# A change to a kernel

A Trainium2 kernel in raw Bass. Each change is traced through the code before it is run; then its result is given, and at the end why.

## The inputs

From the reference program:

~~~python
D_MODEL = 1024
BATCH = 1
SEQ = 128
DEPTH = 2
DEC_BATCH = 1
DEC_SEQ = 512
PAST_LEN = 128
GRID_W = 64
D_MIX = D_MODEL
SSD_WIDTH = D_MIX // 2
SSD_HEAD_DIM = 64
SSD_HEADS = SSD_WIDTH // SSD_HEAD_DIM
SSD_GROUPS = 2
SSD_STATE = 64
SSD_CONV = 5
SSD_CHUNK = 128
SSD_XBC = SSD_WIDTH + 2 * SSD_GROUPS * SSD_STATE
MLA_WIDTH = D_MIX - SSD_WIDTH
MLA_V_DIM = 64
MLA_HEADS = MLA_WIDTH // MLA_V_DIM
MLA_NOPE_DIM = 64
MLA_ROPE_DIM = 32
MLA_Q_RANK = 384
MLA_KV_RANK = 256
ROPE_THETA = 10000.0
Q_BLOCK = 128
D_FF = 2816
N_EXPERTS = 8
TOP_K = 2
D_FF_EXPERT = 1408
N_DENSE_LAYERS = (DEPTH + 1) // 2
N_MOE_LAYERS = DEPTH // 2
N_MOD = 6
EPS = 1e-6
IN_COLS = SSD_WIDTH + SSD_XBC + 2 * SSD_HEADS + MLA_Q_RANK + MLA_KV_RANK + MLA_ROPE_DIM
kernel_name = "hybrid_ssd_mla_prefix_diffusion_step"
~~~

The reference program's inputs, by name, type and shape:

~~~text
x_prompt: float32 [1, 128, 1024]
x_sample: float32 [1, 512, 1024]
cache_ckv: float32 [1, 2, 128, 256]
cache_krope: float32 [1, 2, 128, 32]
state_ssm: float32 [1, 2, 2, 8, 64, 64]
c: float32 [1, 1024]
c_ctx: float32 [1024]
w_mod: float32 [2, 1024, 6144]
b_mod: float32 [2, 6144]
norm_pre_mix: float32 [2, 1024]
norm_post_mix: float32 [2, 1024]
norm_pre_ffn: float32 [2, 1024]
norm_post_ffn: float32 [2, 1024]
w_in: float32 [2, 1024, 1968]
conv_w: float32 [2, 5, 768]
conv_b: float32 [2, 768]
dt_bias: float32 [2, 2, 8]
a_log: float32 [2, 2, 8]
d_skip: float32 [2, 8]
ssd_norm: float32 [2, 512]
q_norm: float32 [2, 384]
w_uq: float32 [2, 384, 768]
kv_norm: float32 [2, 256]
w_ukv: float32 [2, 256, 1024]
mla_norm: float32 [2, 512]
w_out: float32 [2, 1024, 1024]
ffn_w_gate: float32 [1, 1024, 2816]
ffn_w_up: float32 [1, 1024, 2816]
ffn_w_down: float32 [1, 2816, 1024]
moe_router: float32 [1, 1024, 8]
moe_w_gate: float32 [1, 8, 1024, 1408]
moe_w_up: float32 [1, 8, 1024, 1408]
moe_w_down: float32 [1, 8, 1408, 1024]
~~~

## The kernel

This version passes the check below. Parts that the changes do not touch are left out, as marked.

~~~python
import itertools
import math
from contextlib import ExitStack
import concourse.bass as bass
from concourse import mybir
F32 = mybir.dt.float32
F32R = mybir.dt.float32r
U32 = mybir.dt.uint32
ALU = mybir.AluOpType
ACT = mybir.ActivationFunctionType
AX_X = mybir.AxisListType.X
P = 128
D = 1024
KD = D // P
LAT = 512
CTX = 128
T = LAT + CTX
TB = T // P
LB = LAT // P
HT = T // 2
SEQ_OF = [0] * LB + [1]
SSDW, NH, HD, NG, NS = 512, 8, 64, 2, 64
# ... lines 23 to 26 left out
QR, KVR, ROPE, NOPE, VD = 384, 256, 32, 64, 64
# ... lines 28 to 35 left out
IN_COLS = C_KR + ROPE
# ... lines 37 to 39 left out
NE = 8
EPS = 1e-6
# ... lines 42 to 47 left out
class Signal:
    def __init__(self, nc, ctx, name):
        self.sem = ctx.enter_context(nc.semaphore(name))
        self.base = 0
        self.sent = 0
    def up(self, n=1):
        self.sent += n
        return self.sem, n
    def at(self, n):
        return self.sem, self.base + n
# ... lines 58 to 65 left out
        self.nc, self.io, self.ctx = nc, io, ctx
# ... lines 67 to 70 left out
        sb = self.sb
        self.psum = ctx.enter_context(nc.psum_tensor("psum", [P, 8, 512], F32))
        self.x = sb("x", [P, TB, D])
        self.ident = sb("ident", [P, P])
# ... lines 75 to 77 left out
        self.vectors = sb("vectors_sb", [P, VECTOR_COLS])
        self.silu_c = self.vectors[:, 0:2 * KD].rearrange("p (k s) -> p k s", k=KD)
        self.mod = sb("mod", [P, 2, NMOD * KD, 2])
        by_layer = self.vectors[:, 2 * KD:].rearrange("p (l c) -> p l c", l=2)
        views, at = {}, 0
# ... lines 83 to 90 left out
        self.gate_out = sb("gate_out", [P, 2, 2, KD, 2])
        self.stat = sb("stat", [P, TB])
        self.rstd = sb("rstd", [P, TB])
        self.eps = sb("eps", [P, 1])
    def sb(self, name, shape, dt=F32, ctx=None):
        return (ctx or self.ctx).enter_context(self.nc.sbuf_tensor(name, shape, dt))
    def placed(self, name, shape, dt, offset):
        return self.nc.alloc_sbuf_tensor_at(name, shape, dt, offset=offset)
    def sig(self, name):
        if name not in self.signals:
            if self.free:
                self.signals[name] = self.free.pop()
            else:
                self.made.append(name)
                again = self.made.count(name) - 1
                self.signals[name] = Signal(self.nc, self.ctx, f"{name}_{again}" if again else name)
        return self.signals[name]
# ... lines 108 to 120 left out
UNIT = 512
# ... lines 122 to 127 left out
    def __init__(self, p, units, bank, own, tag, ring, banks=1):
        self.p, self.units, self.bank, self.banks, self.ring = p, units, bank, banks, ring
# ... lines 130 to 133 left out
        self.landed = [p.sig(f"weights_landed{r}") for r in range(ring)]
# ... lines 135 to 148 left out
        bank = self.bank + n % self.banks
# ... lines 150 to 170 left out
        bank = self.bank + n % self.banks
# ... lines 172 to 184 left out
    def vectors(self, dve, link, l, which, kinds):
        p = self.p
        if self.units:
            dve.wait_ge(*self.taken.at(len(self.units)))
        if "scale" in kinds:
            scale = p.mod[:, l, (3 * which + 1) * KD:(3 * which + 2) * KD, :]
            link(dve, dve.scalar_tensor_tensor(
                out=p.scale_in[:, l, which], in0=scale, scalar=1.0,
                in1=p.gains[:, l, 2 * which].to_broadcast([P, KD, 2]), op0=ALU.add, op1=ALU.mult))
        if "gate" in kinds:
            gate = p.mod[:, l, (3 * which + 2) * KD:(3 * which + 3) * KD, :]
            link(dve, dve.tensor_tensor(p.gate_out[:, l, which], gate,
                                        p.gains[:, l, 2 * which + 1].to_broadcast([P, KD, 2]), ALU.mult))
# ... lines 198 to 209 left out
    squared, mean, root = p.sig("x_squared"), p.sig("x_mean"), p.sig("x_root")
    with ExitStack() as own:
        mod = Modulation(p, [(0, u) for u in range(2 * D // UNIT)], 0, own, "first", 8, banks=4)
# ... lines 213 to 216 left out
            def _(sp):
                sp.dma_start(p.vectors[:], io["vectors"]).then_inc(*vectors_in.up(16))
                mod.load(sp)
            @block.gpsimd
            def _(pool):
                link = chained(pool_chain)
                pool.memset(p.ident[:], 0.0)
                pool.memset(p.eps[:], EPS)
                pool.memset(p.ones[:], 1.0)
                pool.memset(p.tri[:], 1.0)
                link(pool, pool.memset(far[:], 0.0))
                pool.affine_select(out=p.ident[:], in_=p.ident[:], compare_op=ALU.not_equal, fill=1.0, base=0,
                                   pattern=[[-1, P]], channel_multiplier=1)
                for tile, fill in ((p.tri, 0.0), (far, FAR)):
                    pool.affine_select(out=tile[:, 0], in_=tile[:, 0], compare_op=ALU.is_ge, fill=fill, base=0,
                                       pattern=[[1, P]], channel_multiplier=-1)
                    last = pool.affine_select(out=tile[:, 1], in_=tile[:, 1], compare_op=ALU.is_ge, fill=fill, base=0,
                                              pattern=[[-1, P]], channel_multiplier=1)
                last.then_inc(*consts.up())
            @block.scalar
            def _(act):
                act.dma_start(p.x[:, 0:LB], io["x_sample"].rearrange("o (b p) d -> p (o b) d", p=P)).then_inc(*x_in.up(16))
                act.dma_start(p.x[:, LB], io["x_prompt"].rearrange("o p d -> p (o d)")).then_inc(*x_in.up(16))
                act.wait_ge(*vectors_in.at(16))
                act.activation(p.silu_c, p.silu_c, ACT.Silu).then_inc(*silu_done.up())
                for b in range(TB):
                    squares_of(p, act, b, junk[:], x_in.at(32), squared)
                root_of_means(p, act, mean, root)
            @block.tensor
            def _(pe):
                pe.wait_ge(*wide_ready.at(1))
                pe.wait_ge(*consts.at(1))
                for step in range(len(mod.steps)):
                    mod.on_tensor(pe, step)
            @block.vector
            def _(dve):
                link = chained(dve_c)
                link(dve, dve.memset(p.silu_wide[:], 0.0))
                dve.wait_ge(*consts.at(1))
                dve.tensor_copy(p.far_r[:], far[:])
                dve.tensor_copy(p.ident_r[:], p.ident[:])
                dve.wait_ge(*silu_done.at(1))
                dve.tensor_copy(p.silu_wide[:, :, 0:2], p.silu_c).then_inc(*wide_ready.up())
                for step in range(len(mod.steps)):
                    mod.on_vector(dve, step)
                    if step == 2 * UNIT_STEPS - 1:
                        deviations(p, dve, squared, mean, root)
                mod.vectors(dve, link, 0, 0, ("scale",))
    p.close_stage()
def stage_pre_norm(p, l, which, hT, split=None, weights=None):
    nc = p.nc
    dg, tr, ev, far_ev, hi_done, lo_done = (p.sig(n) for n in (
# ... lines 269 to 275 left out
                def _(sp):
                    for i in range(2):
                        weights.load(sp, i)
# ... lines 279 to 285 left out
            def _(act):
                for b in range(TB):
                    s = SEQ_OF[b]
                    act.wait_ge(*tr.at(b + 1))
                    if split and b >= 2:
                        act.wait_ge(*lo_done.at(b - 1))
                    for k in range(KD // 2, KD):
                        last = act.activation(home(b, k), turned(b, k), ACT.Identity, scale=p.scale_in[:, l, which, k, s:s + 1],
                                              bias=p.mod[:, l, 3 * which * KD + k, s:s + 1])
                    last.then_inc(*far_ev.up())
                    if split:
                        act.wait_ge(*far_ev.at(b + 1))
                        act.wait_ge(*ev.at(b + 1))
                        act.activation(of_block(split[0], b), hf[:, b % 2], ACT.Copy).then_inc(*hi_done.up())
                    if weights and b == 2:
                        weights.split_hi(act, 0)
            @block.tensor
            def _(pe):
                for b in range(TB):
                    pe.wait_ge(*dg.at(b + 1))
                    if b >= 4:
                        pe.wait_ge(*ev.at(b - 3))
                        pe.wait_ge(*far_ev.at(b - 3))
                    for k in range(KD):
                        last = pe.matmul(turned(b, k), p.x[:, b, k * P:(k + 1) * P], diagonal[:, b % 2],
                                         start=True, stop=True)
                    last.then_inc(*tr.up())
                if weights:
                    pe.wait_ge(*lo_done.at(3))
                    weights.begin_groups(pe, 2, split[0], split[1])
# ... lines 316 to 345 left out
class Norm:
    def __init__(self, p, l, which, h, split, junk, diagonal=None, scaled=None, rooms=None):
        self.p, self.l, self.which, self.split, self.junk, self.rooms = p, l, which, split, junk, rooms
        self.diagonal, self.scaled = diagonal, scaled
        self.closed = 0
        self.hi, self.lo = h[:, 0], h[:, 1]
# ... lines 352 to 363 left out
    def statistics(self, act, b, ready):
# ... lines 365 to 368 left out
        act.activation(p.rstd[:, b:b + 1], p.stat[:, b:b + 1], ACT.Sqrt, bias=p.eps[:],
                       scale=1.0 / D).then_inc(*self.root.up())
# ... lines 371 to 382 left out
    def scale(self, act, b):
# ... lines 384 to 388 left out
    def turn(self, pe, b, bank):
        pe.wait_ge(*self.spread_out.at(b + 1 - self.closed))
        for k in range(KD):
            cols = slice(k * P, (k + 1) * P)
            if self.scaled is None:
                last = pe.matmul(self.in_psum(bank, k), self.p.x[:, b, cols], self.diagonal[:, b % 2], start=True, stop=True)
            else:
                last = pe.transpose(self.in_psum(bank, k), self.scaled[:, cols], self.p.ident[:])
        last.then_inc(*self.turned.up())
# ... lines 398 to 405 left out
    def take_far(self, act, b, bank):
        p, l, s = self.p, self.l, SEQ_OF[b]
        act.wait_ge(*self.turned.at(b + 1 - self.closed))
        for k in range(KD // 2, KD):
            last = act.activation(self.home(b)[:, k], self.in_psum(bank, k), ACT.Identity,
                                  scale=p.scale_in[:, l, self.which, k, s:s + 1],
# ... lines 412 to 433 left out
class InWeights:
# ... lines 435 to 438 left out
    def __init__(self, p, l, raw_room, ctx):
        self.p, self.l = p, l
        self.raw = raw_room[:, 0:2 * KD * self.WIDEST].rearrange("p (r c) -> p r c", r=2)
        self.hi = p.sb(f"win_hi{l}", [P, 2, KD * self.WIDEST], F32R, ctx=ctx)
        self.lo = p.sb(f"win_lo{l}", [P, 2, KD * self.WIDEST], F32R, ctx=ctx)
        own = p.stream_signals
        self.landed, (self.hi_done, self.lo_done) = own[0:2], own[2:4]
        self.first_bank, self.begun = 0, 0
    def view(self, tile, i):
        lo, hi = self.PIECES[i]
# ... lines 449 to 451 left out
    def group(self, pe, bank, i, f, half, h_hi, h_lo, by_halves=False):
        p, hi, lo = self.p, self.by_block(self.hi, i), self.by_block(self.lo, i)
# ... lines 454 to 461 left out
    def begin_groups(self, pe, bank, h_hi, h_lo, half_lo=None):
# ... lines 463 to 470 left out
        lo, hi = self.PIECES[i]
# ... lines 472 to 475 left out
    def split_hi(self, act, i):
        act.wait_ge(*self.landed[i % 2].at(16 * (i // 2 + 1)))
        act.activation(self.view(self.hi, i), self.view(self.raw, i), ACT.Copy).then_inc(*self.hi_done.up())
    def split_lo(self, pool, i):
        pool.wait_ge(*self.hi_done.at(i + 1))
        pool.tensor_tensor(self.view(self.lo, i), self.view(self.raw, i), self.view(self.hi, i).bitcast(F32),
                           ALU.subtract).then_inc(*self.lo_done.up())
# ... lines 483 to 505 left out
            def _(sp):
                for i in pieces[2:]:
                    w.load(sp, i)
                for name in ("dt_bias", "a_log", "d_skip"):
                    row = io[name][l].rearrange("a b -> (a b)") if name != "d_skip" else io[name][l]
                    sp.dma_start(t[name][:], row.partition_broadcast(P)).then_inc(*small_ahead.up(16))
                for d in range(2):
                    for g in range(2):
                        sp.dma_start(t["stl"][:, d, :, g * NS:(g + 1) * NS],
                                     io["state_ssm"][0, l, d, 4 * g:4 * g + 4].rearrange(
                                         "(j h) q n -> (h q) j n", h=2)).then_inc(*state_ahead.up(16))
            @block.gpsimd
            def _(pool):
                pool.memset(pad[:, :, 0:2], 0.0)
                pool.memset(pad[:, :, 2 + LAT:6 + LAT], 0.0)
                pool.memset(pad[:, :, PADW - 2:PADW], 0.0).then_inc(*pads.up())
                for i in pieces[1:]:
                    w.split_lo(pool, i)
# ... lines 524 to 596 left out
def stage_ssd(p, l, t):
# ... lines 598 to 613 left out
    with ExitStack() as own:
        def sb(name, shape):
            return p.sb(f"ssd_{name}{l}", shape, ctx=own)
# ... lines 617 to 637 left out
        mod = Modulation(p, modulation_units(l)[0], 7, own, f"ssd{l}", 8)
# ... lines 639 to 648 left out
        with nc.Block() as block:
            @block.sync
            def _(sp):
                mod.load(sp)
                sp.dma_start(t["past"], io["cache_ckv"][0, l]).then_inc(*ahead_in.up(16))
                sp.dma_start(t["kvrow"], io["kv_norm"][l].partition_broadcast(P)).then_inc(*ahead_in.up(16))
                sp.dma_start(t["cos"], io["rope_cos"].rearrange("(b p) r -> p b r", p=P)).then_inc(*ahead_in.up(16))
                sp.dma_start(t["sin"], io["rope_sin"].rearrange("(b p) r -> p b r", p=P)).then_inc(*ahead_in.up(16))
                sp.wait_ge(*fin_out.at(1))
                for d in range(2):
                    for g in range(2):
                        sp.dma_start(io["new_ssm"][0, l, d, 4 * g:4 * g + 4].rearrange("(j h) q n -> (h q) j n", h=2),
                                     stl[:, d, :, g * NS:(g + 1) * NS]).then_inc(*fin_stored.up(16))
                sp.wait_ge(*fin_stored.at(64))
# ... lines 663 to 714 left out
            def _(pe):
# ... lines 716 to 720 left out
                for i, b in enumerate(turn_order):
# ... lines 722 to 725 left out
                    pe.transpose(p.psum[:, 5 + b // 4, (b % 4) * P:(b % 4 + 1) * P], xbc[:, 4, b * P:(b + 1) * P],
                                 p.ident[:]).then_inc(*turned.up())
# ... lines 728 to 807 left out
            def _(dve):
# ... lines 809 to 838 left out
                dve.tensor_tensor(te, cd, la, ALU.subtract).then_inc(*la_sb.up())
                dve.wait_ge(*lnd_ready.at(2))
                dve.tensor_tensor(by_block(bias[:]), natural(lnd), by_block(la), ALU.subtract).then_inc(*bias_ready.up())
# ... lines 842 to 858 left out
                def advance(n):
                    first = cdg[:, 0, n, :]
                    both = bass.AP(tensor=first.tensor, offset=first.offset,
# ... lines 862 to 886 left out
                for b in range(TB):
                    f, r = seg[:, b % 2, 0], seg[:, b % 2, 1]
                    if b == TB - 1:
                        dve.wait_ge(*squares.at(2 * TB))
                        stat = t["stat"]
                        dve.tensor_scalar(stat[:, 0], stat[:, 0], 1.0 / QR, EPS, ALU.mult, ALU.add)
                        dve.tensor_scalar(stat[:, 1], stat[:, 1], 1.0 / KVR, EPS, ALU.mult, ALU.add).then_inc(*lat_mean.up())
# ... lines 894 to 918 left out
                dve.reciprocal(t["rstd"][:], t["rstd"][:])
# ... lines 920 to 922 left out
def raw_out(t, i):
    if i == 2:
        return t["qkv_room"][:, 4 * D:4 * D + OUT_QUARTER]
    return t["room"][:, D + i % 3 * OUT_QUARTER:D + (i % 3 + 1) * OUT_QUARTER]
def load_out(p, sp, l, t, i):
    sp.dma_start(raw_out(t, i), p.io["w_out"][l, i]).then_inc(*p.sig(f"wo_landed{i}").up(16))
def stage_attention(p, l, t, slots=None):
    nc, io = p.nc, p.io
# ... lines 931 to 936 stand in the diff
        "at_probs_rest_out", "at_part_squares", "at_part_mean", "at_part_root"))
    kvn, krt_ready, lat_tr = p.sig("at_kvn"), p.sig("at_krt"), p.sig("at_lat_turned")
# ... lines 939 to 946 left out
    dve_c = p.sig("dve_chain")
    QF, VF = QR // P, KVR // P
# ... lines 949 to 954 stand in the diff
            cut[0] += n
            names = "abc"[0:len(shape)]
            return room[:, cut[0] - n:cut[0]].rearrange(f"p ({' '.join(names)}) -> p {' '.join(names)}",
                                                        **dict(zip(names, shape)))
        def rounded(name, at, shape):
            return p.placed(f"at_{name}{l}", [P, *shape], F32R, at)
# ... lines 961 to 999 left out
        mod = Modulation(p, modulation_units(l)[1], 7, own, f"at{l}", 6)
        PAIRS = NH // 2
        items = [(j, b, 2 * j + side) for j in range(PAIRS) for b in range(LB) for side in range(2)] + \
# ... lines 1003 to 1012 left out
        with nc.Block() as block:
            @block.sync
            def _(sp):
# ... lines 1016 to 1028 left out
                sp.wait_ge(*o_ps.at(PAIRS - 1))
# ... lines 1030 to 1035 left out
            def _(pool):
                pool.memset(krt[:], 0.0).then_inc(*zeroed.up())
                if slots:
                    pool.memset(zeros[:], 0.0).then_inc(*zeroed.up())
            @block.scalar
            def _(act):
                def keep_outputs(g):
                    act.wait_ge(*o_ps.at(g + 1))
                    if g >= 1:
                        act.wait_ge(*o_turned.at(g))
                    act.activation(oT[:], p.psum[:, 6], ACT.Copy).then_inc(*o_kept.up())
                def scale_queries(b):
                    act.activation(cq[:, b], cq[:, b], ACT.Copy, scale=rstd[:, 0, b:b + 1]).then_inc(*cqn.up())
                def high_latents(b):
# ... lines 1050 to 1053 left out
                    act.activation(cq_hi[:, QF - 1, b * P:(b + 1) * P], p.psum[:, bank, KVR:KVR + P], ACT.Copy,
                                   scale=gq[:, QF - 1:QF])
# ... lines 1056 to 1127 left out
                for n, (g, b, h) in enumerate(items):
# ... lines 1129 to 1133 left out
                    act.activation(prob[:, n % 2, 0:hi - lo].rearrange("p (a k) -> p a k", a=2),
                                   p.psum[:, 2 * (n % 2):2 * (n % 2) + 2, 0:w], ACT.Exp,
                                   bias=mx[:, n % (2 * NH), 1:2], scale=SCALE,
# ... lines 1137 to 1139 left out
                    if n in returns:
                        keep_outputs(returns[n])
# ... lines 1142 to 1150 stand in the diff
                    pe.wait_ge(*qt_ready.at(b + 1))
                    if b < 2:
# ... lines 1153 to 1155 left out
                    for h in range(NH):
                        first = h // 2 * 2 * QD + h % 2 * NOPE
                        last = pe.transpose(p.psum[:, 4 + 2 * (b % 2) + h // 4, (h % 4) * P:(h % 4 + 1) * P],
                                            qtok[:, b % 2, first:first + P], p.ident[:])
                    last.then_inc(*tr_ps.up())
                pe.wait_ge(*ahead_in.at(0))
                for k in range(VF):
                    last = pe.transpose(p.psum[:, 4, k * P:(k + 1) * P], past[:, k * P:(k + 1) * P], p.ident[:])
                last.then_inc(*lat_tr.up())
                def turn_latents(b):
# ... lines 1166 to 1174 left out
                    pe.transpose(p.psum[:, bank, VF * P:(VF + 1) * P], cq[:, b, (QF - 1) * P:QF * P],
                                 p.ident[:]).then_inc(*lat_tr.up())
# ... lines 1177 to 1224 left out
                for n in range(KB):
                    pe.wait_ge(*gm_ev.at(TB + PAIRS + n - 1))
                    if n < 2:
                        pe.wait_ge(*k_rest.at(PAIRS + n - 1))
# ... lines 1229 to 1234 left out
                pe.wait_ge(*gm_ev.at(TB + PAIRS + KB))
                pe.wait_ge(*kr_out.at(1))
                def scores(n):
# ... lines 1238 to 1242 left out
                    for part in range(2):
                        rows = rows_of[h % 2]
# ... lines 1245 to 1270 left out
                def context_outputs():
                    pe.wait_ge(*pt_ev.at(len(items)))
                    pe.wait_ge(*o_ev.at(PAIRS))
# ... lines 1274 to 1278 left out
                def turn_outputs(g):
                    pe.wait_ge(*o_kept.at(g + 1))
                    for i in range(4):
                        last = pe.transpose(p.psum[:, 6, i * P:(i + 1) * P], oT[:, i * P:(i + 1) * P], p.ident[:])
# ... lines 1283 to 1285 left out
                for n in range(len(items)):
                    if n + 2 < len(items):
# ... lines 1288 to 1291 left out
                    if n in returns:
                        turn_outputs(returns[n])
# ... lines 1294 to 1300 stand in the diff
                def rotate(u, b, lead):
                    def over(ap):
# ... lines 1303 to 1336 left out
                def low_queries(k):
                    dve.wait_ge(*wq_high.at(k + 1))
                    dve.tensor_tensor(wq_lo[:, k], wq[:, k], wq_hi[:, k].bitcast(F32), ALU.subtract).then_inc(*wq_low.up())
                def low_keys_values(half, k):
                    dve.wait_ge(*wkv_high.at(half * VF + k + 1))
                    dve.tensor_tensor(by_head(wkv_lo[half][:, k]), raw_half(half, k), by_head(wkv_hi[:, half, k].bitcast(F32)),
                                      ALU.subtract).then_inc(*wkv_low.up())
# ... lines 1344 to 1357 left out
                for b in range(TB):
# ... lines 1359 to 1364 left out
                    if b < LB:
                        pairs = qtok[:, b % 2].rearrange("p (j c) -> p j c", j=PAIRS)[:, :, NOPE:NOPE + 2 * ROPE]
                        rotate(pairs.rearrange("p j (s r) -> p j s r", s=2), b, (PAIRS, 2)).then_inc(*qt_ready.up())
# ... lines 1368 to 1371 left out
                    else:
                        dve.engine_nop().then_inc(*qt_ready.up())
# ... lines 1374 to 1381 left out
                for n in range(KB):
                    dve.wait_ge(*gm_ps.at(TB + PAIRS + n + 1))
# ... lines 1384 to 1393 left out
                def take_group(g):
# ... lines 1395 to 1403 left out
                    dve.tensor_tensor(out, src, sums.to_broadcast(list(sums.shape) + [VD]), ALU.mult).then_inc(*o_ev.up())
                largest(0)
                largest(1)
                for n, (g, b, h) in enumerate(items):
                    if n - 1 in step_at:
                        mod.on_vector(dve, step_at[n - 1])
                    if n + 2 < len(items):
# ... lines 1411 to 1414 left out
                    if g < PAIRS:
                        home = probT[:, g % 2, h % 2, :, b * P:(b + 1) * P]
                        last = dve.tensor_copy(home[:, 0:LB], p.psum[:, 4].rearrange("p (k q) -> p k q", k=LB))
                    else:
                        last = dve.tensor_copy(probT_ctx[:, h], p.psum[:, 4, 0:P])
# ... lines 1420 to 1436 stand in the diff
            last = pe.matmul(p.psum[:, first_bank + 2 * s + k // 4, (k % 4) * P:(k % 4 + 1) * P],
                             p.gate_out[:, l, which, k, s:s + 1].to_broadcast([P, P]), p.ident[:], start=True, stop=True)
    last.then_inc(*gr_ps.up())
def stage_out_proj(p, l, t, h, ahead=None, r=None):
    nc, io = p.nc, p.io
    landed = [p.sig(f"wo_landed{i}") for i in range(4)]
    hi_done, lo_done, y_out = p.sig("weights_hi"), p.sig("weights_lo"), p.sig("yt_out")
    sq, mean, root, rs, yn, tr, ev = (p.sig(n) for n in (
        "pn_squares", "pn_mean", "pn_root", "pn_rstd", "pn_scaled", "pn_turned", "pn_evicted"))
    gr_ps, gr_ev, mm, sq2, m2, r2, res = (p.sig(n) for n in (
        "gate_ps", "gate_out", "out_ps", "out_squares", "out_mean", "out_root", "residual"))
    dve_c, padded, spent = p.sig("dve_chain"), p.sig("router_padded"), p.sig("out_spent")
    with ExitStack() as own:
        def sb(name, shape):
            return p.sb(f"op_{name}{l}", shape, ctx=own)
# ... lines 1452 to 1458 stand in the diff
        norm = Norm(p, l, 1, h, l % 2 == 0, used_up, scaled=scaled)
        stat, rstd = t["part_stat"], t["part_rstd"]
        stat2, rstd2 = sb("stat2", [P, TB, 2]), sb("rstd2", [P, TB])
        yf = t["qkv_room"][:, 0:2 * D].rearrange("p (r k c) -> p r k c", r=2, k=KD)
        rows = t["qkv_room"][:, 2 * D:4 * D].rearrange("p (s c) -> p s c", s=2)
        upd = t["qkv_room"][:, 4 * D:6 * D].rearrange("p (r c) -> p r c", r=2)
        y_hi, y_lo = (p.sb(f"op_y_{n}{l}", [P, 2, KD, P], F32R, ctx=own) for n in ("hi", "lo"))
        parts = (t["y_ssd"], t["o"])
        def sums(b):
            return p.psum[:, 4 + 2 * (b % 2):6 + 2 * (b % 2)]
        with nc.Block() as block:
# ... lines 1470 to 1476 stand in the diff
                        ahead.load(sp, i)
                if r:
                    sp.wait_ge(*padded.at(1))
                    sp.dma_start(r["wr"][:, :, 0:NE], io["moe_router"][0].rearrange("(k p) e -> p k e", p=P)).then_inc(
                        *p.sig("router_in").up(16))
# ... lines 1482 to 1491 stand in the diff
                    for j, part in enumerate(parts):
                        last = act.activation(part[:, b], part[:, b], ACT.Copy, scale=rstd[:, b, j:j + 1])
# ... lines 1494 to 1519 stand in the diff
                                   accum_out=stat2[:, b, half:half + 1]).then_inc(*sq2.up())
# ... lines 1521 to 1525 left out
                for b in range(TB - 1):
# ... lines 1527 to 1533 left out
                    norm.scale(act, b)
                square(TB - 1, 0)
                finish_norm(TB - 2)
                if ahead:
                    for i in range(2):
                        act.wait_ge(ahead.landed[i], 16)
                        ahead.high(act, i)
# ... lines 1541 to 1571 stand in the diff
                                last = pe.matmul(out, y[:, b % 2, k, :], w[:, i, k, :],
                                                 start=(k == 0 and n == 0), stop=(k == KD - 1 and n == 2))
                        if i % 2 == 1:
                            last.then_inc(*mm.up())
                        if b == TB - 1 and i == 2:
                            last.then_inc(*spent.up())
            @block.vector
            def _(dve):
                link = chained(dve_c)
# ... lines 1581 to 1592 stand in the diff
                                                 gain[:, k:k + 1], None, ALU.mult)
                    last.then_inc(*ev.up())
                    dve.wait_ge(*ev.at(b + 1))
                    if b >= 2:
                        dve.wait_ge(*mm.at(2 * (b - 1)))
# ... lines 1598 to 1612 stand in the diff
                        dve.wait_ge(*root.at(1))
                        dve.reciprocal(rstd[:, LB], rstd[:, LB]).then_inc(*rs.up())
                    else:
                        norm.take_near(dve, b - 1, 2 * (b % 2))
                    take_residual(p, dve, link, b, sums(b), rows, upd, stat2, rstd2, sq2.at(2 * b + 2), m2, r2.at(b + 1), res)
# ... lines 1618 to 1623 left out
                if ahead:
                    dve.wait_ge(*spent.at(1))
                    dve.wait_ge(ahead.hi_done, 1)
# ... lines 1627 to 1638 left out
def take_residual(p, dve, link, b, src, rows, upd, stat2, rstd2, squared, m2, rooted, res):
# ... lines 1640 to 1642 left out
    dve.tensor_scalar(stat2[:, b, 0:1], stat2[:, b, 0:1], 1.0 / D, EPS, ALU.mult, ALU.add).then_inc(*m2.up())
# ... lines 1644 to 1659 left out
def router_programs(p, l, hT, r, last):
    nc, io = p.nc, p.io
    r_in, lg_ps, lg_rows, lg_turned, best, e2_done, turned_act, iota_done, pos_ps, ht_ps = (
        p.sig(n) for n in ("router_in", "router_ps", "router_rows", "router_turned", "router_best", "router_exp",
                           "router_ht_act", "router_iota", "router_pos", "router_ht_ps"))
# ... lines 1665 to 1672 left out
    def sb(name, shape, dt=F32):
        at = cursor[0]
        cursor[0] += -(-4 * math.prod(shape[1:]) // 32) * 32
        return p.placed(f"rt_{name}{l}", shape, dt, at)
    rows = sb("rows", [P, T])
# ... lines 1678 to 1686 left out
    place, chosen = sb("place", [P, TB, NE]), sb("chosen", [P, 2, TB, NE])
# ... lines 1688 to 1691 left out
    before = sb("before", [P, MAX_BLOCKS, NE])
    eb, fresh, after = sb("eb", [P, MAX_BLOCKS]), sb("fresh", [P, MAX_BLOCKS]), sb("after", [P, 1])
# ... lines 1694 to 1706 left out
    def on_pool(pool):
# ... lines 1708 to 1710 left out
        pool.tensor_tensor(strict[:], p.tri[:, 0], p.ident[:], ALU.subtract).then_inc(*strict_ready.up())
# ... lines 1712 to 1761 left out
        for half in range(2):
# ... lines 1763 to 1769 left out
    def on_scalar(act):
# ... lines 1771 to 1782 left out
        act.activation(rows[:, 512:T], p.psum[:, 1, 0:T - 512], ACT.Copy).then_inc(*rest_rows.up())
# ... lines 1784 to 1792 left out
    def on_vector(dve, spare_time):
        link = chained(dve_c)
# ... lines 1795 to 1797 left out
        dve.tensor_copy(rows[:, 0:512], p.psum[:, 0]).then_inc(*lg_rows.up())
# ... lines 1799 to 1816 left out
        dve.tensor_tensor(diff[:], top[:, :, 1], top[:, :, 0], ALU.subtract).then_inc(*best.up())
# ... lines 1818 to 1871 left out
EXPERT_PIECES = GU + FT
# ... lines 1873 to 1887 left out
def stage_routed_experts(p, l, hT, r, last):
# ... lines 1889 to 1892 left out
    hi_done, lo_done, piece_done = sem("ex_hi_done"), sem("ex_lo_done"), sem("ex_piece_done")
# ... lines 1894 to 1906 left out
    with ExitStack() as own:
        def sb(name, shape, dt=F32):
            return p.sb(f"ex_{name}{l}", shape, dt, ctx=own)
        at = r["at"]
# ... lines 1911 to 1930 left out
        MIXED = TB - 2
# ... lines 1932 to 1941 left out
        with nc.Block() as block:
# ... lines 1943 to 2007 left out
            def _(act):
# ... lines 2009 to 2019 left out
                with act.Fori(0, MAX_BLOCKS) as b:
                    with act.If(b < n):
                        def gate(g):
# ... lines 2023 to 2060 left out
                for b in range(MIXED):
                    act.wait_ge(*fetched[b].at(32))
                    act.activation(got[:, b, 0], got[:, b, 0], ACT.Copy,
                                   scale=r["share"][:, 0, b:b + 1]).then_inc(*shared.up())
                for b in range(MIXED, TB):
                    for j in range(2):
                        act.activation(diagonal[:, b - MIXED, j], p.ident[:], ACT.Copy,
                                       scale=r["share"][:, j, b:b + 1]).then_inc(*turned_share.up())
# ... lines 2069 to 2071 left out
                for b in range(TB):
# ... lines 2073 to 2080 left out
                    act.activation(rstd2[:, b:b + 1], stat2[:, b:b + 1], ACT.Sqrt, bias=eps[:, 0:1],
                                   scale=1.0 / D).then_inc(*r2.up())
# ... lines 2083 to 2166 left out
            def _(dve):
# ... lines 2168 to 2226 left out
                def add_last(b):
                    dve.wait_ge(*z_done.at(b + 1))
                    dve.wait_ge(*blended.at(b + 1))
                    rows = got[:, b, 0].rearrange("p (a c) -> p a c", a=2)
# ... lines 2231 to 2235 left out
                for b in range(TB):
# ... lines 2237 to 2240 left out
                    rows = got[:, b, 0].rearrange("p (a c) -> p a c", a=2) if b < MIXED else last_sums(b)
# ... lines 2242 to 2247 left out
DENSE_DEEP = max(DENSE_PARTS)
DENSE_RING_AT = 4 * (DENSE_DEEP * T + 2 * D)
class DenseWeights:
    RING = 6
    def __init__(self, p, l, room, at):
# ... lines 2253 to 2256 left out
        sem = lambda name: p.ctx.enter_context(p.nc.semaphore(f"{name}{l}"))
        self.landed = [sem(f"ex_raw_in{r}") for r in range(2)]
        self.hi_done, self.lo_done = sem("ex_hi_done"), sem("ex_lo_done")
# ... lines 2260 to 2262 left out
            self.pieces += [(kind, f, None) for f in tiles for kind in ("gate", "up")]
            if n + 1 < len(DENSE_PARTS):
                self.pieces += [("half", f, dh) for dh in range(2) for f in tiles]
# ... lines 2266 to 2281 left out
        part = slice(0, self.size(i))
        act.activation(self.wh[:, i % self.RING, part], self.room[:, i % 2, part], ACT.Copy).then_inc(self.hi_done, 1)
    def low(self, dve, i):
        part = slice(0, self.size(i))
        dve.tensor_tensor(self.wl[:, i % self.RING, part], self.room[:, i % 2, part],
                          self.wh[:, i % self.RING, part].bitcast(F32), ALU.subtract).then_inc(self.lo_done, 1)
def stage_dense(p, l, h, acc, side, w, at, following, last):
# ... lines 2289 to 2295 left out
    before, x_done, square_last, residual_last = last
    hi, lo = h[:, 0], h[:, 1]
    hh = p.placed(f"ex_hh{l}", [P, DENSE_DEEP, T], F32R, at)
    rows = p.placed(f"ex_rows{l}", [P, 2 * D], F32, at + 4 * DENSE_DEEP * T)
# ... lines 2300 to 2303 left out
    scaled, even, upd = side[:, 0:D], side[:, D:2 * D], side[:, 2 * D:3 * D]
# ... lines 2305 to 2330 left out
        def _(sp):
            for i in range(2, n_pieces):
                sp.wait_ge(w.lo_done, i - 1)
                w.load(sp, i)
            sp.wait_ge(*block_done.at(TB))
            following.load(sp, 0)
            sp.wait_ge(*res.at(TB))
            following.load(sp, 1)
# ... lines 2339 to 2568 left out
        def sb(name, shape, where=self.mixer):
            return p.sb(f"mx_{name}{l}", shape, ctx=where)
# ... lines 2571 to 2575 left out
            "stat": sb("stat", [P, 2, TB]), "rstd": sb("rstd", [P, 2, TB]),
# ... lines 2577 to 2599 left out
        self.last = stage_out_proj(p, l, t, h, ahead, r)
# ... lines 2601 to 2604 left out
def build(nc, io):
    with ExitStack() as ctx:
# ... lines 2607 to 2609 left out
        p.gate_rows = nc.dram_tensor("gate_rows", (P, 2 * KD), F32, kind="Internal").ap()
# ... lines 2611 to 2614 left out
        r = {"kept_x": nc.dram_tensor("kept_x", (T, D), F32, kind="Internal").ap(),
             "slot": p.sb("slot", [P, 2, TB], U32), "share": p.sb("share", [P, 2, TB]), "final": p.sb("final", [P, 2, TB]),
             "final_rows": nc.dram_tensor("final_rows", (P, 2, TB), F32, kind="Internal").ap(),
             "gate_by_seq": nc.dram_tensor("gate_by_seq", (2, D), F32, kind="Internal").ap(),
# ... lines 2619 to 2652 left out
    rows = LAT // 64
    row = np.repeat(np.arange(rows, dtype=np.float32), 64)
    col = np.tile(np.arange(64, dtype=np.float32), rows)
    half = ROPE // 2
# ... lines 2657 to 2665 left out
    both = np.concatenate([first, second[..., NOPE:], second[..., :NOPE]], axis=-1)
# ... lines 2667 to 2671 left out
    for lo, hi, deep in GROUPS:
        both = np.concatenate([g[..., lo:hi], u[..., lo:hi]], axis=-1)
        both = both.reshape(NE, KD // deep, deep, P, 2 * (hi - lo)).transpose(0, 1, 3, 2, 4)
# ... lines 2675 to 2681 left out
    both = np.stack([a.pop("c")[0], a.pop("c_ctx")])
# ... lines 2683 to 2692 left out
    rows = a["w_in"].reshape(2, KD, P, IN_COLS).transpose(0, 2, 1, 3)
# ... lines 2694 to 2719 left out
~~~

## The check

Each version is built for the chip and then run in the instruction-level simulator with its race detector on. The run must end, and the outputs must be finite and agree with the reference within bounds. A version can fail by a data race, a semaphore race, a deadlock, NaN or inf, wrong values, a read of memory that it has not written, or a refusal by the build. The simulator fills memory that was never written with NaN and refuses most reads of bytes that still belong to an earlier tile.

## Change 1, to the kernel above

~~~diff
--- before.py
+++ after.py
@@ -931,6 +931,8 @@
     w_in, cache_in = [p.sig(f"at_w_in{k}") for k in range(QR // P)], p.sig("at_cache_in")
     wq_high, wq_low, wkv_high, wkv_low = (p.sig(n) for n in ("at_wq_high", "at_wq_low", "at_wkv_high", "at_wkv_low"))
     q_rest, k_rest = p.sig("at_q_rest_out"), p.sig("at_k_rest_out")
+    part_recip, gate_ready, first_hi = p.sig("at_part_recip"), p.sig("at_gate_ready"), p.sig("at_out_first_hi")
+    scaled, turned_first, gate_first = p.sig("pn_scaled"), p.sig("pn_turned"), p.sig("gate_ps")
     ahead_in, wkv_in = p.sig("at_ahead_in"), p.sig("at_wkv_in")
     cqn, cq_tr = p.sig("at_cqn"), p.sig("at_cq_turned")
     pt5_ev, part_sq, part_mean, part_root = (p.sig(n) for n in (
@@ -949,6 +951,8 @@
     with ExitStack() as own:
         def sb(name, shape, dt=F32):
             return p.sb(f"at_{name}{l}", shape, dt, ctx=own)
+        first_hi_w, first_lo_w = first_out_weights(p, l)
+        first_raw = raw_out(t, 0).rearrange("p (k c) -> p k c", k=KD)
         room, cut = t["room"], [0]
         def carve(*shape):
             n = math.prod(shape)
@@ -1142,9 +1146,12 @@
                     if n >= len(items) - LB:
                         act.wait_ge(*o_ev.at(PAIRS))
                         part_squares(o, n - (len(items) - LB), 1)
-                keep_outputs(PAIRS)
                 act.wait_ge(*part_mean.at(1))
                 act.activation(t["part_rstd"][:, 0:LB], t["part_stat"][:, 0:LB], ACT.Sqrt).then_inc(*part_root.up())
+                act.wait_ge(*part_recip.at(1))
+                act.activation(t["y_ssd"][:, 0], t["y_ssd"][:, 0], ACT.Copy, scale=t["part_rstd"][:, 0, 0:1])
+                keep_outputs(PAIRS)
+                act.activation(o[:, 0], o[:, 0], ACT.Copy, scale=t["part_rstd"][:, 0, 1:2]).then_inc(*scaled.up())
             @block.tensor
             def _(pe):
                 def turn_queries(pe, b):
@@ -1294,7 +1301,12 @@
                     if n in step_at:
                         mod.on_tensor(pe, step_at[n])
                 context_outputs()
+                pe.wait_ge(*gate_ready.at(1))
+                gate_row_pieces(p, pe, l, 0, 0, 0, 2)
                 turn_outputs(PAIRS)
+                gate_row_pieces(p, pe, l, 0, 0, 1, 3).then_inc(*gate_first.up())
+                pe.wait_ge(*scaled.at(1))
+                turn_parts(p, pe, (t["y_ssd"], o), 0).then_inc(*turned_first.up())
             @block.vector
             def _(dve):
                 link = chained(dve_c)
@@ -1420,17 +1432,37 @@
                     last.then_inc(*pt_ev.up())
                     if n in returns:
                         take_group(returns[n])
+                    if n == len(items) - 3:
+                        mod.vectors(dve, link, l, 0, ("gate",))
+                        mod.vectors(dve, link, l, 1, ("scale", "gate"))
+                        if l == 0:
+                            mod.vectors(dve, link, 1, 0, ("scale",))
+                        dve.engine_nop().then_inc(*gate_ready.up())
                 dve.wait_ge(*part_sq.at(TB + LB))
                 stat = t["part_stat"][:, 0:LB]
                 dve.tensor_scalar(stat, stat, 1.0 / SSDW, EPS, ALU.mult, ALU.add).then_inc(*part_mean.up())
+                dve.wait_ge(*p.sig("wo_landed0").at(16))
+                dve.tensor_copy(first_hi_w, first_raw).then_inc(*first_hi.up())
                 dve.wait_ge(*part_root.at(1))
-                dve.reciprocal(t["part_rstd"][:, 0:LB], t["part_rstd"][:, 0:LB])
+                dve.reciprocal(t["part_rstd"][:, 0:LB], t["part_rstd"][:, 0:LB]).then_inc(*part_recip.up())
+                dve.wait_ge(*first_hi.at(1))
+                dve.tensor_tensor(first_lo_w, first_raw, first_hi_w.bitcast(F32), ALU.subtract)
                 take_group(PAIRS)
-                mod.vectors(dve, link, l, 0, ("gate",))
-                mod.vectors(dve, link, l, 1, ("scale", "gate"))
-                if l == 0:
-                    mod.vectors(dve, link, 1, 0, ("scale",))
     p.close_stage()
+OUT_WEIGHTS = [P, 4, 2, KD, D // 4]
+def first_out_weights(p, l):
+    both = p.placed(f"op_w_first{l}", [P, 2, KD, D // 4], F32R, p.nc.sbuf_base)
+    return both[:, 0], both[:, 1]
+def turn_parts(p, pe, parts, b):
+    for k in range(KD):
+        last = pe.transpose(p.psum[:, 2 * (b % 2) + k // 4, (k % 4) * P:(k % 4 + 1) * P],
+                            parts[k // 4][:, b, (k % 4) * P:(k % 4 + 1) * P], p.ident[:])
+    return last
+def gate_row_pieces(p, pe, l, which, s, half, bank):
+    for k in range(4 * half, 4 * half + 4):
+        last = pe.matmul(p.psum[:, bank, (k % 4) * P:(k % 4 + 1) * P],
+                         p.gate_out[:, l, which, k, s:s + 1].to_broadcast([P, P]), p.ident[:], start=True, stop=True)
+    return last
 def gate_rows(p, pe, l, which, gr_ps, gr_ev, first_bank=0):
     for s in range(2):
         for k in range(KD):
@@ -1452,7 +1484,8 @@
         quarter = D // 4
         def raw(i):
             return raw_out(t, i).rearrange("p (k c) -> p k c", k=KD)
-        w_hi, w_lo = (p.sb(f"op_w_{n}{l}", [P, 4, KD, quarter], F32R, ctx=own) for n in ("hi", "lo"))
+        both = p.sb(f"op_w{l}", OUT_WEIGHTS, F32R, ctx=own)
+        w_hi, w_lo = both[:, :, 0], both[:, :, 1]
         gain = p.group_norms[:, l]
         junk = t["room"][:, 0:512]
         used_up, scaled = (t[n][:, 0:2].rearrange("p b c -> p (b c)") for n in ("y_ssd", "o"))
@@ -1470,7 +1503,6 @@
             @block.sync
             def _(sp):
                 load_out(p, sp, l, t, 2)
-                sp.wait_ge(*lo_done.at(1))
                 load_out(p, sp, l, t, 3)
                 if ahead:
                     for i in range(2):
@@ -1482,10 +1514,6 @@
                     for b in range(TB - 1):
                         sp.wait_ge(*res.at(b + 1))
                         sp.dma_start(r["kept_x"][b * P:(b + 1) * P], p.x[:, b]).then_inc(*p.sig("x_kept").up(16))
-            @block.gpsimd
-            def _(pool):
-                pool.wait_ge(*landed[0].at(0))
-                pool.tensor_copy(w_hi[:, 0], raw(0)).then_inc(*hi_done.up())
             @block.scalar
             def _(act):
                 def scale_parts(b):
@@ -1494,26 +1522,26 @@
                     last.then_inc(*yn.up())
                 def split_hi(i):
                     act.wait_ge(*landed[i].at(16 * (i // 2)))
-                    act.wait_ge(*hi_done.at(i))
                     act.activation(w_hi[:, i], raw(i), ACT.Copy).then_inc(*hi_done.up())
-                scale_parts(0)
+                def keep_rows(n, bank):
+                    act.wait_ge(*gr_ps.at(n))
+                    act.activation(rows[:, n].rearrange("p (a c) -> p a c", a=2), p.psum[:, bank:bank + 2],
+                                   ACT.Copy).then_inc(*gr_ev.up())
+                split_hi(1)
+                keep_rows(0, 2)
+                keep_rows(1, 6)
                 scale_parts(1)
+                split_hi(2)
+                split_hi(3)
                 act.activation(junk, parts[1][:, LB], ACT.Square, accum_out=stat[:, LB, 1:2]).then_inc(*sq.up())
-                split_hi(1)
-                act.wait_ge(*gr_ps.at(1))
-                for s in range(2):
-                    last = act.activation(rows[:, s].rearrange("p (a c) -> p a c", a=2), p.psum[:, 4 + 2 * s:6 + 2 * s], ACT.Copy)
-                last.then_inc(*gr_ev.up())
-                split_hi(2)
                 scale_parts(2)
-                split_hi(3)
                 scale_parts(3)
                 act.wait_ge(*mean.at(1))
                 act.activation(rstd[:, LB], stat[:, LB], ACT.Sqrt).then_inc(*root.up())
                 act.wait_ge(*rs.at(1))
                 scale_parts(LB)
-                act.wait_ge(*tr.at(2))
-                act.wait_ge(*lo_done.at(4))
+                act.wait_ge(*tr.at(1))
+                act.wait_ge(*lo_done.at(3))
                 def square(b, half):
                     act.wait_ge(*mm.at(2 * b + half + 1))
                     act.activation(used_up[:, 0:512], p.psum[:, 4 + 2 * (b % 2) + half], ACT.Square,
@@ -1541,31 +1569,28 @@
             @block.tensor
             def _(pe):
                 def turn(b):
-                    pe.wait_ge(*yn.at(b + 1))
+                    pe.wait_ge(*yn.at(b))
                     if b >= 2:
                         pe.wait_ge(*ev.at(b - 1))
-                    for k in range(KD):
-                        part = parts[k // 4]
-                        last = pe.transpose(p.psum[:, 2 * (b % 2) + k // 4, (k % 4) * P:(k % 4 + 1) * P],
-                                            part[:, b, (k % 4) * P:(k % 4 + 1) * P], p.ident[:])
-                    last.then_inc(*tr.up())
-                turn(0)
-                gate_rows(p, pe, l, 0, gr_ps, gr_ev, 4)
-                turn(1)
-                pe.wait_ge(*gr_ev.at(1))
+                    turn_parts(p, pe, parts, b).then_inc(*tr.up())
+                gate_row_pieces(p, pe, l, 0, 1, 0, 6)
+                gate_row_pieces(p, pe, l, 0, 1, 1, 7).then_inc(*gr_ps.up())
                 for b in range(TB):
                     pe.wait_ge(*y_out.at(b + 1))
                     if b >= 2:
                         pe.wait_ge(*res.at(b - 1))
                     for i in range(4):
-                        if i == 1 and b >= 1 and b + 1 < TB:
+                        if i == 1 and b + 1 < TB:
+                            if b == 0:
+                                pe.wait_ge(*gr_ev.at(2))
                             if b >= 2:
                                 pe.wait_ge(*norm.near.at(b - 1))
                                 pe.wait_ge(*norm.far.at(b - 1))
                             turn(b + 1)
                         if i == 3 and b >= 1:
                             norm.turn(pe, b - 1, 2 * (b % 2))
-                        pe.wait_ge(*lo_done.at(i + 1))
+                        if i >= 1:
+                            pe.wait_ge(*lo_done.at(i))
                         out = p.psum[:, 4 + 2 * (b % 2) + i // 2, (i % 2) * quarter:(i % 2 + 1) * quarter]
                         for k in range(KD):
                             for n, (y, w) in enumerate(((y_hi, w_hi), (y_hi, w_lo), (y_lo, w_hi))):
@@ -1581,12 +1606,12 @@
                 if r:
                     dve.memset(r["wr"], 0.0).then_inc(*padded.up())
                 def split_lo(i):
-                    dve.wait_ge(*hi_done.at(i + 1))
+                    dve.wait_ge(*hi_done.at(i))
                     dve.tensor_tensor(w_lo[:, i], raw(i), w_hi[:, i].bitcast(F32), ALU.subtract).then_inc(*lo_done.up())
-                dve.wait_ge(*landed[0].at(0))
                 dve.wait_ge(*landed[1].at(0))
                 def take_turned(b):
-                    dve.wait_ge(*tr.at(b + 1))
+                    if b >= 1:
+                        dve.wait_ge(*tr.at(b))
                     for k in range(KD):
                         last = dve.tensor_scalar(yf[:, b % 2, k],
                                                  p.psum[:, 2 * (b % 2) + k // 4, (k % 4) * P:(k % 4 + 1) * P],
@@ -1598,15 +1623,14 @@
                     link(dve, dve.tensor_copy(y_hi[:, b % 2], yf[:, b % 2]))
                     dve.tensor_tensor(y_lo[:, b % 2], yf[:, b % 2], y_hi[:, b % 2].bitcast(F32),
                                       ALU.subtract).then_inc(*y_out.up())
-                split_lo(0)
                 take_turned(0)
-                dve.wait_ge(*sq.at(1))
-                dve.tensor_scalar(stat[:, LB], stat[:, LB], 1.0 / SSDW, EPS, ALU.mult, ALU.add).then_inc(*mean.up())
                 split_lo(1)
                 for i in range(2, 4):
                     dve.wait_ge(*landed[i].at(16))
                     split_lo(i)
-                dve.wait_ge(*gr_ev.at(1))
+                dve.wait_ge(*sq.at(1))
+                dve.tensor_scalar(stat[:, LB], stat[:, LB], 1.0 / SSDW, EPS, ALU.mult, ALU.add).then_inc(*mean.up())
+                dve.wait_ge(*gr_ev.at(2))
                 for b in range(TB - 1):
                     take_turned(b + 1)
                     if b == 0:
~~~

### Trace

1. Hunks in order.
   - Attention names: `part_recip`, `gate_ready`, `first_hi`, plus handles on `pn_scaled`, `pn_turned`, `gate_ps`.
   - Attention memory: `first_out_weights` places `op_w_first{l}` at `nc.sbuf_base`. `first_raw` views `room[:, D:3D]`.
   - Attention ACT tail: waits `part_recip`, scales `y_ssd[:, 0]`, runs `keep_outputs(PAIRS)`, scales `o[:, 0]`.
   - Attention PE tail: gate pieces to banks 2 and 3, then the turn of block 0 to banks 0 and 1.
   - Attention DVE: `mod.vectors` moves to `n == len(items) - 3`, and the split of weight quarter 0 is added.
   - Helpers: `turn_parts`, `gate_row_pieces`, `OUT_WEIGHTS`.
   - Out projection memory: one tensor `op_w{l}` of `[P, 4, 2, KD, 256]`.
   - Out projection SP: the `lo_done.at(1)` wait goes. The Pool block goes.
   - Out projection ACT, PE and DVE: reordered, with `yn`, `tr`, `hi_done` and `lo_done` lowered by one, and `gr_ps`/`gr_ev` split in two.

2. Layout of the weights. `op_w_first` is `[P, 2, KD, 256]`, 2·8·256·4 = 16384 bytes per partition, hi then lo. `op_w{l}` holds index 0 of its size-4 dimension in the same 16384 bytes and in the same order. `w_hi = both[:, :, 0]` and `w_lo = both[:, :, 1]` match. The total is 4·16384 = 65536 bytes, equal to the former two tensors of 32768. Do the bases agree? In attention the placement comes before the first `p.sb` of `own`. In the out projection `op_w{l}` is the first allocation of `own`. They agree if nothing is allocated in an outer context between the stages. Those lines (2577 to 2599) are left out. The printed `DenseWeights` gets its room and address as arguments. Nothing printed shifts the base.

3. Who else uses those 16 KiB in attention? Tensors allocated after the placement may share them, and their declarations (961 to 999) are left out. The DVE copy comes after `dve.wait_ge(*part_sq.at(TB + LB))`. ACT issues the last part square after the exp of the last item, so exp and max work is over. DVE's own last probability copies precede it too. PE's context output may still be reading `probT_ctx` and values. Whether those lie in the first 16 KiB cannot be settled from the printed lines, so this access stays a risk rather than a finding.

4. The source `first_raw`. DVE waits `wo_landed0.at(16)`. The old out projection used `landed[0].at(0)`, so quarter 0 is loaded in the attention stage and its 16 increments are counted there. SP passes `o_ps.at(PAIRS - 1)` = 3, which PE reaches before the tail. The full 16 means the data has landed, as the Trainium skill's DMA page states. The lo subtraction waits for `first_hi.at(1)`. The Pool copy is replaced by a DVE copy from F32 to F32R in SBUF, which is legal.

5. Early `mod.vectors`. There are 4·4·2 = 32 pair items plus 8 context items, 40 in all, so the insertion is at n = 37. It waits `taken.at(len(self.units))`, and `taken` comes from mod steps on the same DVE at `step_at[n - 1]`. Could this wait on later DVE work? Steps with keys up to 36 have been issued by n = 37. A key of 37 or 38 would be fatal, but the construction of `step_at` is left out. The vector operations are linked, so the `engine_nop` that raises `gate_ready` follows their completion and not only their dispatch.

6. Attention tail, hunting for a cycle.
   - DVE: `part_sq`, `part_mean`, landed, hi copy, wait `part_root`, reciprocal with `part_recip`, lo, then `take_group(PAIRS)`.
   - ACT: `part_mean`, root, `part_recip`, scale `y_ssd`, keep (waits for the context output from PE), scale `o`, `scaled`.
   - PE: context output, `gate_ready`, pieces, `turn_outputs` (waits `o_kept`), pieces, `scaled`, turn.

   PE's context output needs `pt_ev` for all 40 and `o_ev.at(4)`, both earlier on DVE. DVE needs PE only in the last group. No cycle appears.

7. PSUM banks in that tail. Exp reads banks `2 * (n % 2)` and the next, 0 to 3. PE waits for all `pt_ev`, and each needs its item's exp, so banks 0 to 3 have no reader left when pieces go to 2 and 3. The output of heads stays in bank 6, read by ACT and DVE. The turn of block 0 goes to banks 0 and 1. No bank × quadrant is shared with the concurrent DVE read of bank 6. Each turn or piece uses `start=True` or a transpose, and nothing accumulates across them.

8. Operands of the scaling. `o[:, 0]` is complete at `o_ev.at(PAIRS)`, awaited before the part squares. `take_group(PAIRS)` concerns the context block, apart from `o[:, 0]`. `part_rstd[:, 0, 0:1]` and `[:, 0, 1:2]` are read after `part_recip`. The squares that read the unscaled values are earlier on ACT.

9. Stage boundary. `take_turned(0)` now has no wait for its input, and PE reads quarter 0 of the weights with none. Near its end the former attention stage had a reciprocal of `part_rstd` that carried no increment, and the next stage's ACT read it. That needs a barrier at the end of the block. The same barrier covers the turn, the lo tensor and the `scaled` rows. `gr_ps.at(0)` means base, which includes the attention stage's increment if `close_stage` carries sent counts, as the old `landed[0].at(0)` requires.

10. Weight counters. ACT raises `hi_done` for i = 1, 2, 3 to 1, 2, 3, and DVE waits `hi_done.at(i)`. `lo_done` becomes 1, 2, 3, and PE waits `lo_done.at(i)` for i ≥ 1. ACT later waits `lo_done.at(3)`, all of them. SP's load of quarter 3 goes to `room[:, D:3D]`, where quarter 0 was, whose readers finished in attention. Quarter 2 shares `upd`, and DVE finishes `split_lo(2)`, which follows `hi_done.at(2)`, before any residual.

11. Gate rows. PE starts with banks 6 and 7, then `gr_ps` 1. ACT: `split_hi(1)`, rows 0 from banks 2 and 3, rows 1 from banks 6 and 7, `gr_ev` 2. At b = 0, i = 1 PE waits `gr_ev.at(2)` before turn(1) overwrites banks 2 and 3. Outputs of b = 0 use banks 4 and 5, and b = 1 uses 6 and 7, later. DVE waits `gr_ev.at(2)` before the rows are used.

12. Turns. `yn` rises to 1 to 4 for blocks 1 to 4, and turn(b) waits `yn.at(b)`. `tr` is b after turn(b). turn(2) waits `ev.at(1)`, raised by `take_turned(0)`. turn(4) waits `ev.at(3)` and the near and far waits of norm at b = 3. At b = 4 `b + 1 < TB` fails. ACT's `tr.at(1)` covers the last read of `y_ssd[:, 0:2]` and `o[:, 0:2]` before `used_up` and `scaled` are written, since turn(0) lies in the earlier stage.

13. Order of waits in the out projection. DVE: `take_turned(0)`, split_lo 1 to 3, `sq`, `mean`, `gr_ev`, `take_turned(1)`, then `root` and `rs`. ACT reaches split_hi(3) and the square before `mean`, and scales block 4 after `rs`. PE's turn(1) needs only `y_out.at(1)`, `gr_ev` and `yn.at(1)`. Every wait is met by earlier work.

14. Forecast. Counters, banks and layout close. The riskiest new access is the DVE write of `op_w_first` over attention's memory. `part_sq.at(TB + LB)` orders it after most users, but the remaining ones are unseen. Second is the early wait at n = 37. No printed line yields a fault, so a pass is the likelier outcome.

Verdict before the run: it passes the check (chance of passing: 75 in 100).

### Result

The version read memory that it had not written, or went out of bounds.

~~~text
RuntimeError: Attempt to read data for sbuf tensor op_w0 (id: 97) accessed memory that's potentially conflicting with
  - op_w_first0_2276 (line 98, 
~~~

## Trying a fix

The message refuses a read through `op_w0` (id 97) of bytes tied to `op_w_first0_2276`, made at line 98, the `placed` helper; it is cut there. Step 2 compared offsets and sizes only, and step 9 only ordering. Attention's `tensor_copy` and subtraction write quarter 0 through `first_hi_w` and `first_lo_w`, views of `op_w_first0`. The out projection then enters a second tensor, `op_w{l}`, over the same 16384 bytes. Nothing writes its index 0, because the Pool copy and `split_lo(0)` are gone, yet the matmuls read `w[:, 0, k, :]`. Matching addresses and a barrier do not transfer ownership. The read has to use the tensor that wrote the bytes, so that very object must be handed over. A second `placed` call would make another owner. Quarters 1 to 3 need their own tensor above the reserved bytes. Both layers share this code.

~~~diff
--- before.py
+++ after.py
@@ -953,4 +953,5 @@
             return p.sb(f"at_{name}{l}", shape, dt, ctx=own)
         first_hi_w, first_lo_w = first_out_weights(p, l)
+        t["first_out_w"] = (first_hi_w, first_lo_w)
         first_raw = raw_out(t, 0).rearrange("p (k c) -> p k c", k=KD)
         room, cut = t["room"], [0]
@@ -1450,5 +1451,5 @@
                 take_group(PAIRS)
     p.close_stage()
-OUT_WEIGHTS = [P, 4, 2, KD, D // 4]
+OUT_WEIGHTS = [P, 3, 2, KD, D // 4]
 def first_out_weights(p, l):
     both = p.placed(f"op_w_first{l}", [P, 2, KD, D // 4], F32R, p.nc.sbuf_base)
@@ -1485,6 +1486,7 @@
         def raw(i):
             return raw_out(t, i).rearrange("p (k c) -> p k c", k=KD)
+        p.sb(f"op_w_room{l}", [P, 2, KD, quarter], F32R, ctx=own)
         both = p.sb(f"op_w{l}", OUT_WEIGHTS, F32R, ctx=own)
-        w_hi, w_lo = both[:, :, 0], both[:, :, 1]
+        w_hi, w_lo = ([t["first_out_w"][n]] + [both[:, i, n] for i in range(3)] for n in range(2))
         gain = p.group_norms[:, l]
         junk = t["room"][:, 0:512]
@@ -1523,5 +1525,5 @@
                 def split_hi(i):
                     act.wait_ge(*landed[i].at(16 * (i // 2)))
-                    act.activation(w_hi[:, i], raw(i), ACT.Copy).then_inc(*hi_done.up())
+                    act.activation(w_hi[i], raw(i), ACT.Copy).then_inc(*hi_done.up())
                 def keep_rows(n, bank):
                     act.wait_ge(*gr_ps.at(n))
@@ -1595,5 +1597,5 @@
                         for k in range(KD):
                             for n, (y, w) in enumerate(((y_hi, w_hi), (y_hi, w_lo), (y_lo, w_hi))):
-                                last = pe.matmul(out, y[:, b % 2, k, :], w[:, i, k, :],
+                                last = pe.matmul(out, y[:, b % 2, k, :], w[i][:, k, :],
                                                  start=(k == 0 and n == 0), stop=(k == KD - 1 and n == 2))
                         if i % 2 == 1:
@@ -1608,5 +1610,5 @@
                 def split_lo(i):
                     dve.wait_ge(*hi_done.at(i))
-                    dve.tensor_tensor(w_lo[:, i], raw(i), w_hi[:, i].bitcast(F32), ALU.subtract).then_inc(*lo_done.up())
+                    dve.tensor_tensor(w_lo[i], raw(i), w_hi[i].bitcast(F32), ALU.subtract).then_inc(*lo_done.up())
                 dve.wait_ge(*landed[1].at(0))
                 def take_turned(b):
~~~

Quarter 0 is now written and read through one tensor, and the other quarters through another that shares no byte with it. The untouched reservation of 16384 bytes plus 49152 for `op_w{l}` keeps the total at 65536 and every later base where it was. Waits are unchanged. The handover assumes that both stages receive the same `t`, as `part_rstd` suggests. What remains is a hidden fault in the unseen overlays, in attention or in the weights loaded ahead. Chance of passing: 77 in 100.

The patched version failed with a data race.

~~~text
RaceCondition: Single-core race (core 0)
WRITE(ex_w_lo0_465) without proper synchronization with prior op READ(op_w0) which is PE instruction #2334, but this WRITE is only synchronized with PE instructions through #2331.
Prior Instruction I-4771 :  PE Matmult out=[dt.float32@psum_set+2816:[[4096, 128], [1, 256]]] in=[dt.float32r@op_w0_set+8192:[[12288, 128], [1, 256]], dt.float32r@op_y_lo0_set:[[2048, 128], [1, 128]]] start_tensor_calc=False stop_tensor_calc=False tile_size=(128, 128) tile_position=(0, 0) 
Current Instruction I-4954 : DVE TensorTensor wait:S[ex_hi_done0]>=1 out=[dt.float32r@ex_w_lo0_465_set:[[6144, 128], [1, 1024]]] in=[dt.float32@side_set:[[3440, 128], [1, 1024]], dt.float32@ex_w_hi0_464_set:[[6144, 128], [1, 1024]]] op=AluOpType.subtract  update:S[ex_lo_done0]++1
~~~

### A second try, on top of the first

The first try cured its fault: the ownership refusal is gone and a race that it hid now shows. The DVE subtraction writing `ex_w_lo0_465` is ordered after PE only through #2331, while PE #2334 reads `op_w0`. That read starts at element 8192 of rows of 12288, and each quarter takes 4096, so it is the high half of quarter 3. PSUM element 2816 is 5·512 + 256: `i == 3`, in bank 5, which blocks 0, 2 and 4 use; with `spent` awaited, block 4. `spent` rises at `i == 2`. The change interleaved high and low parts, so quarter 3's high part moved from byte 24576 to 49152, where quarter 2's low part lay. Thus `spent` no longer frees what the ahead weights overlay. DVE needs block 4's last matmul, `mm` count `2 * TB`; returning to the old layout would break the handed-over quarter's reservation.

~~~diff
--- before.py
+++ after.py
@@ -1650,4 +1650,5 @@
                 if ahead:
                     dve.wait_ge(*spent.at(1))
+                    dve.wait_ge(*mm.at(2 * TB))
                     dve.wait_ge(ahead.hi_done, 1)
                     ahead.low(dve, 0)
~~~

PE raises `mm` twice per block, so 10 is block 4's `i == 3`, after every read of `op_w0`; the early low piece then follows it. PE's final matmuls appear to need nothing from DVE beyond this wait, so a cycle is unlikely. The write of `ex_w_hi0` by ACT keeps its ordering; its first piece had run before this message, but the second piece could still meet quarter 3. Later unseen overlays are the other risk. Chance of passing: 80 in 100.

The patched version passed the check.

The run confirms the handover and the later wait; no chip ran it. The handover moves nothing in memory. The `mm` wait cures a real race and makes DVE's wait for `spent` just before it redundant, giving up an overlap: DVE's early low piece no longer runs beside block 4's last output matmuls. ACT's second high piece raised no race. Another place to mend may be the order of the parts inside `op_w{l}`, with the high parts of quarters 1 to 3 before their low parts; that was not run.

## Why change 1 failed

The deciding rule comes from the check's text: the simulator refuses most reads, under another tensor, of bytes that still belong to an earlier one. Before the change, the Pool copy and `split_lo(0)` wrote quarter 0 in the same stage and under the same tensors that the matmuls read.

The second rule is that a semaphore frees only the reads that precede its increment. `spent` covers quarters 0 to 2, so weights written behind it may overlay only those. Formerly all high parts lay before all low parts, and the bytes that DVE reused held a quarter that was already finished. Interleaving kept the 65536 bytes but put a quarter still being read there.

With equal bases, hi and lo of quarter 0 lie at identical offsets and a chip would probably read the right bytes, making the first objection one of the checker only. The patched version is consistent with equal bases but does not prove them; no chip run was made. The second fault is a missing order between two engines, which a chip can meet.

The trace in hindsight. Step 2 went wrong. It established that "`w_hi = both[:, :, 0]` and `w_lo = both[:, :, 1]` match" in layout, then asked only whether the bases agree. The check's own text, "refuses most reads of bytes that still belong to an earlier tile", and the two separate names in `first_out_weights` and `p.sb(f"op_w{l}", ...)` showed the fault before the run.

Its total of 65536 also hid the second fault: an equal total does not keep each quarter at its old offset. Step 10 counted `hi_done` and `lo_done` but never asked what `spent`, raised at `i == 2`, still frees. The overlay itself is placed by left-out lines, so this could be a suspicion only.

Step 9 stood on the spot of the first fault: "PE reads quarter 0 of the weights with none" treats ordering alone and never asks who wrote those bytes under that name. Step 14 then ranked the DVE write over attention's memory as the main risk. Its sentence "No printed line yields a fault" was false, since the write under `op_w_first` and the read under `op_w` are both printed.

The early `mod.vectors`, the write over attention's memory and the changed counters remain in the patched version, so those suspicions were no fault.

To carry over. When a change fills a buffer in one stage through a placed tensor and reads it in the next through a separately allocated one, check that every read uses the handle that was written, since matching offsets and layout do not satisfy this simulator. When it also reorders the parts of a buffer, check which part each release semaphore now frees for whatever is laid over it.
